# A change to a kernel

A Trainium2 kernel in Tile. Each change is traced through the code before it is run; then its result is given, and at the end why.

## The inputs

From the reference program:

~~~python
D_MODEL = 1024
BATCH = 1
SEQ = 128
DEPTH = 2
DEC_BATCH = 1
DEC_SEQ = 256
PAST_LEN = 128
GRID_W = 64
MLA_HEADS = 6
MLA_NOPE = 64
MLA_ROPE = 32
MLA_QK = MLA_NOPE + MLA_ROPE
MLA_V = 64
Q_LORA = 256
KV_LORA = 128
NA_HEADS = 6
NA_HD = 64
NA_KR = 8
NA_KW = 16
DF_HEADS = 4
DF_HD = 64
DF_QK = 32
MLA_W = MLA_HEADS * MLA_V
NA_W = NA_HEADS * NA_HD
DF_W = DF_HEADS * DF_HD
MIX_W = MLA_W + NA_W + DF_W
SPLIT_SIZES = (Q_LORA, KV_LORA, MLA_ROPE, NA_W, NA_W, NA_W, DF_W, DF_W, DF_W)
IN_COLS = Q_LORA + KV_LORA + MLA_ROPE + 3 * NA_W + 3 * DF_W
D_FF = -(-8 * D_MODEL // (3 * 256)) * 256
ROPE_BASE = 10000.0
EPS = 1e-6
Q_BLOCK = 128
NEG = -1e30
kernel_name = 'hybrid_mla_natten_diff_dit_step'
~~~

The reference program's inputs, by name, type and shape:

~~~text
x_prompt: float32 [1, 128, 1024]
x_sample: float32 [1, 256, 1024]
cache_mla_ckv: float32 [1, 2, 128, 128]
cache_mla_krope: float32 [1, 2, 128, 32]
cache_na_k: float32 [1, 2, 6, 128, 64]
cache_na_v: float32 [1, 2, 6, 128, 64]
cache_df_k: float32 [1, 2, 4, 128, 64]
cache_df_v: float32 [1, 2, 4, 128, 64]
c: float32 [1, 1024]
c_ctx: float32 [1024]
w_mod: float32 [2, 1024, 6144]
b_mod: float32 [2, 6144]
g_mix: float32 [2, 1024]
w_in: float32 [2, 1024, 2336]
g_qa: float32 [2, 256]
w_uq: float32 [2, 256, 576]
g_kva: float32 [2, 128]
w_ukv: float32 [2, 128, 768]
g_mla_q: float32 [2, 96]
g_mla_k: float32 [2, 96]
g_na_q: float32 [2, 64]
g_na_k: float32 [2, 64]
na_rpb: float32 [2, 6, 15, 31]
g_df_q: float32 [2, 32]
g_df_k: float32 [2, 32]
df_lq1: float32 [2, 32]
df_lk1: float32 [2, 32]
df_lq2: float32 [2, 32]
df_lk2: float32 [2, 32]
g_df_sub: float32 [2, 64]
w_out: float32 [2, 1024, 1024]
g_ffn: float32 [2, 1024]
w_gate: float32 [2, 1024, 2816]
w_up: float32 [2, 1024, 2816]
w_down: float32 [2, 2816, 1024]
~~~

## The kernel

This version passes the check below. Parts that the changes do not touch are left out, as marked.

~~~python
import math
from contextlib import ExitStack
import numpy as np
import concourse.bass as bass
import concourse.tile as tile
from concourse import mybir
from concourse._compat import with_exitstack
F32 = mybir.dt.float32
F32R = mybir.dt.float32r
AF = mybir.ActivationFunctionType
ALU = mybir.AluOpType
AX = mybir.AxisListType
P = 128
DM = 1024
KD = DM // P
NT = 384
NL = 256
DEPTH = 2
DFF = 2816
KF = DFF // P
IN_COLS = 2336
# ... lines 22 to 28 stand in the diff
CA_CKV, CA_KR, CA_NAK, CA_NAV, CA_DFK, CA_DFV, CA_W = 0, 128, 160, 544, 928, 1184, 1440
KEY0 = {"P": 0, 0: 128, 1: 256, 2: 384}
@with_exitstack
def trunk(ctx: ExitStack, tc, xT_d, cv_d, pcol_d, prow_d, cache_d, dfk_d, rope_d, bias_d, ident_d,
          w_mod, w_in, w_uq, w_ukv, w_out, w_gate, w_up, w_down, yT_d, new_d):
    nc = tc.nc
    PSUM = bass.MemoryType.PSUM
    cst = ctx.enter_context(tc.tile_pool(name="cst", bufs=1))
    act = ctx.enter_context(tc.tile_pool(name="act", bufs=1))
    par = ctx.enter_context(tc.tile_pool(name="par", bufs=1))
    raw = ctx.enter_context(tc.tile_pool(name="raw", bufs=3))
    wsp = ctx.enter_context(tc.tile_pool(name="wsp", bufs=3))
    sm = ctx.enter_context(tc.tile_pool(name="sm", bufs=4))
    ps_m = ctx.enter_context(tc.tile_pool(name="ps_m", bufs=1, space=PSUM))
    cnt = [0]
    def nm(s):
        cnt[0] += 1
        return f"{s}_{cnt[0]}"
    def bank(pool, tag):
        return pool.tile([P, 512], F32, tag=tag, name=nm(tag))
    pools = {}
    def phase(name, **tags):
        if "es" in pools:
            pools["es"].close()
            pools.clear()
        pools["es"] = e = ExitStack()
        for t, n in tags.items():
            pools[t] = e.enter_context(tc.tile_pool(name=f"ps_{name}_{t}", bufs=n, space=PSUM))
    def acc(tag="a"):
        return bank(pools[tag], tag)
    def small(n):
        return sm.tile([P, 16], F32, tag="small", name=nm("small"), bufs=32)[:, :n]
    def tps():
        return bank(pools["t"], "t")
# ... lines 63 to 74 left out
    ident = cst.tile([P, P], F32, name="ident")
    nc.gpsimd.dma_start(ident, ident_d)
    identr = cst.tile([P, P], F32R, name="identr")
# ... lines 78 to 81 left out
        r = raw.tile([P, 2048], F32, tag="raw", name=nm("raw"))
# ... lines 83 to 92 left out
        hi = wsp.tile([P, 1024], F32R, tag="wh", name=nm("wh"))[:, :a * b].rearrange("p (a b) -> p a b", a=a)
        lo = wsp.tile([P, 1024], F32R, tag="wl", name=nm("wl"))[:, :a * b].rearrange("p (a b) -> p a b", a=a)
        nc.scalar.activation(hi, src, AF.Copy)
        nc.vector.tensor_tensor(lo, src, hi.bitcast(F32), op=ALU.subtract)
# ... lines 97 to 125 left out
    def w_get(*key, ahead=2):
        want = next(i for i, o in enumerate(w_order) if o[0] == key)
        while w_next[0] <= min(want + ahead, len(w_order) - 1):
            k, rk, src, rs, ks, cs, shape = w_order[w_next[0]]
            r = w_raw(rk, src, rs)
            w_ready[k] = split(r[:, ks, cs], shape)
            w_next[0] += 1
        return w_ready.pop(key)
    def mm3(out, sh, sl, mh, ml, first, last):
        nc.tensor.matmul(out, sh, mh, start=first, stop=False)
        nc.tensor.matmul(out, sh, ml, start=False, stop=False)
        nc.tensor.matmul(out, sl, mh, start=False, stop=last)
# ... lines 138 to 150 left out
                t = raw.tile([P, 2, 2, 512], F32, tag="raw", name=nm("raw"))
# ... lines 152 to 162 left out
        nb = n // P
        pt = tps().rearrange("p (b r) -> p b r", r=P)
# ... lines 165 to 180 left out
    def mod_steps(n):
        while n > 0 and mod_q:
            try:
                next(mod_q[0])
                n -= 1
            except StopIteration:
                mod_q.pop(0)
    def mod_until(gen):
        if gen in mod_q:
            for _ in gen:
                pass
            mod_q.remove(gen)
# ... lines 193 to 204 left out
            nc.vector.tensor_tensor(st["acc"], st["acc"], sq, op=ALU.add)
        else:
            st["last"] = sq
    def norm_rstd(st, tag):
        pm = acc(tag)
        for i, sq in enumerate((st["acc"], st["last"])):
            for t in range(3):
                nc.tensor.matmul(pm[:, t:t + 1], sq[:, t * P:(t + 1) * P], ones[:, 0:1],
                                 start=(i == 0 and t == 0), stop=(i == 1 and t == 2))
        ms = small(3)
        nc.vector.tensor_scalar(ms, pm[:, :3], 1.0 / DM, EPS, op0=ALU.mult, op1=ALU.add)
        rs = small(3)
        nc.gpsimd.tensor_tensor(rs, ms, mhalf[:, :3], op=ALU.pow)
        dg = sm.tile([P, 3, P], F32, tag="row", name=nm("dg"), bufs=5)
        for t in range(3):
            nc.vector.tensor_scalar(dg[:, t, :], ident, rs[:, t:t + 1], None, op0=ALU.mult)
        yield
        bc = acc(tag)
        nc.tensor.matmul(bc[:, :NT], ones, dg, start=True, stop=True)
        yield bc[:, :NT]
# ... lines 225 to 243 left out
    def rsqrt(out, in_, eps):
        n = in_.shape[1]
        t = small(16)
        nc.gpsimd.tensor_scalar(t[:, :n], in_, eps, None, op0=ALU.add)
        nc.gpsimd.tensor_tensor(out, t[:, :n], mhalf[:, :n], op=ALU.pow)
    def bc3(ap, n):
        return ap.unsqueeze(2).to_broadcast([P, ap.shape[1], n])
    def bcm(ap, n):
        return ap.unsqueeze(1).to_broadcast([P, n, ap.shape[1]])
    def rot_into(out, x, n, cs, tmp):
        nc.vector.tensor_tensor(tmp, x, bcm(cs[:, 0, :], n), op=ALU.mult)
        for s in range(2):
            o4, x4 = (v.rearrange("p n (h s e) -> p n h s e", h=2, s=2) for v in (out, x))
            c4 = cs[:, 1, :].rearrange("p (h s e) -> p h s e", h=2, s=2)[:, :, s, :]
            nc.vector.tensor_tensor(o4[:, :, :, s, :], x4[:, :, :, 1 - s, :],
                                    c4.unsqueeze(1).to_broadcast([P, n, 2, 8]), op=ALU.mult)
        nc.vector.tensor_tensor(out, out, tmp, op=ALU.add)
# ... lines 261 to 273 stand in the diff
            for h in range(2):
                for _ in mod_set(0, [h * 512, h * 512 + 256, 1024 + h * 512, 1024 + h * 512 + 256], 256):
                    pass
                mod_aff(0, 0, 4 * h, 4 * h + 4)
                norm_apply(0, bc1s, hh, hl, 4 * h, 4 * h + 4)
# ... lines 279 to 285 stand in the diff
                                for k in range(2):
                                    s = slice(t * P, (t + 1) * P)
                                    mm3(z0[ci][t][:, :n], hh[:, kb + k, s], hl[:, kb + k, s], wh[:, k, :], wl[:, k, :],
                                        kb + k == 0, False)
            mod_gens, early = {}, []
            for key in ((0, 1), (0, 2), (1, 0), (1, 1), (1, 2)):
                mod_gens[key] = mod_full(*key, pre=early if key == (1, 1) else ())
                mod_q.append(mod_gens[key])
        es = ExitStack()
        ws = es.enter_context(tc.tile_pool(name=f"ws{l}", bufs=1))
        wk = es.enter_context(tc.tile_pool(name=f"wk{l}", bufs=2))
        def tok(n=576, dt=F32):
            return wk.tile([P, 576], dt, tag="tok", name=nm("tok"), bufs=6)[:, :n]
        def heads(ap, h):
            return ap.rearrange("p (h d) -> p h d", h=h)
        def units(h, dims, dt=F32):
            return (ws.tile([P, 3, NT], dt, tag="qu", name=nm("qu"), bufs=3)[:dims, :h, :],
                    ws.tile([P, 3, 512], dt, tag="ku", name=nm("ku"), bufs=3)[:dims, :h, :])
        dma = nc.sync if l == 0 else nc.gpsimd
        cache = ws.tile([P, 160], F32, name=f"cache{l}")
        dma.dma_start(cache, cache_d[l, :, 0:160])
        prow = par.tile([P, PR_W], F32, tag="prow", name=nm("prow"))
        nc.gpsimd.dma_start(prow, prow_d[l:l + 1, :].to_broadcast([P, PR_W]))
        wuq = ws.tile([P, 2, 576], F32, tag="m1", name=nm("wuq"))
        dma.dma_start(wuq, w_uq[l].rearrange("(k p) c -> p k c", p=P))
        m2 = ws.tile([P, 1536], F32, tag="m2", name=nm("m2"))
        wukv = m2[:, 768:]
        dma.dma_start(wukv, w_ukv[l])
        tabs = {}
        for name, off in (("mq", PR_MQ + 64), ("mk", PR_MK + 64), ("dq", PR_DQ), ("dk", PR_DK)):
            tb = par.tile([P, 2, 2, 32], F32, tag="tab" + name, name=nm("tab"))
# ... lines 317 to 326 left out
        lq = prow[:, PR_L:PR_L + 128].rearrange("p (a b c) -> p a b c", a=2, b=2)
        nc.vector.tensor_tensor(lp, lq[:, :, 0, :], lq[:, :, 1, :], op=ALU.mult)
        ls = small(2)
        nc.vector.tensor_reduce(ls, lp, axis=AX.X, op=ALU.add)
        le = small(2)
        nc.scalar.activation(le, ls, AF.Exp)
        lam = par.tile([P, 1], F32, tag="lam", name=nm("lam"))
        nc.vector.tensor_scalar(lam, le[:, 0:1], le[:, 1:2], lam_init, op0=ALU.subtract, op1=ALU.add)
        nlam = par.tile([P, 1], F32, tag="nlam", name=nm("nlam"))
# ... lines 336 to 348 stand in the diff
            for kb in range(4 if begun else 0, KD, 2):
                wh, wl = w_get("in", l, c0, kb)
                for t in range(3):
                    s = slice(t * P, (t + 1) * P)
                    for k in range(2):
                        mm3(z[t][:, :n], hh[:, kb + k, s], hl[:, kb + k, s], wh[:, k, :], wl[:, k, :],
# ... lines 355 to 371 stand in the diff
            nc.scalar.activation(junk[:, 0, :], src, AF.Square, scale=96.0 ** -0.5, accum_out=ms)
            nc.gpsimd.tensor_scalar(mskr[:, i:i + 1], ms, EPS, None, op0=ALU.add)
            if tab is None:
                nc.vector.tensor_tensor(krt[:, i, :], src, prow[:, PR_MK + 64:PR_MK + 96], op=ALU.mult)
            else:
                rot_into(krt[:, i:i + 1, :], src.unsqueeze(1), 1, tab, junk[:, 1:2, :])
        key_rope(0, cache[:, CA_KR:CA_KR + 32], None)
        def done_a(t, z):
            ms = small(2)
            junk = tok()
            nc.scalar.activation(junk[:, 0:256], z[:, 0:256], AF.Square, scale=1.0 / 16, accum_out=ms[:, 0:1])
            nc.scalar.activation(junk[:, 256:384], z[:, 256:384], AF.Square, scale=128.0 ** -0.5, accum_out=ms[:, 1:2])
            rs = small(2)
            rsqrt(rs, ms, EPS)
            n = tok()
            nc.scalar.activation(n[:, 384:416], z[:, 384:416], AF.Copy)
            nc.vector.tensor_scalar(n[:, 0:256], z[:, 0:256], rs[:, 0:1], None, op0=ALU.mult)
            nc.vector.tensor_scalar(n[:, 256:384], z[:, 256:384], rs[:, 1:2], None, op0=ALU.mult)
            key_rope(1 + t, n[:, 384:416], tabs["mk"][:, t] if t < 2 else None)
            if t == 2:
                nck = tok()
# ... lines 393 to 420 stand in the diff
                nc.scalar.activation(junk[:, :288], zq[:, :288], AF.Square)
                nc.vector.tensor_reduce(ms[:, 3 * c:3 * c + 3], heads(junk[:, :288], 3), axis=AX.X, op=ALU.add)
                zz.append(zq)
            rs = small(6)
            rsqrt(rs, ms, 96 * EPS)
            n = heads(tok(), 6)
            tail = n[:, :, 64:96]
            tmp, tmp2 = (wk.tile([P, 8, 32], F32, tag="rt", name=nm("rt"), bufs=3)[:, :6, :] for _ in range(2))
            for c in range(2):
                hs = slice(3 * c, 3 * c + 3)
                zv = heads(zz[c][:, :288], 3)
                nc.vector.tensor_tensor(n[:, hs, 0:64], zv[:, :, 0:64], bc3(rs[:, hs], 64), op=ALU.mult)
                nc.vector.tensor_tensor(tmp2[:, hs, :], zv[:, :, 64:96], bc3(rs[:, hs], 32), op=ALU.mult)
            if t < 2:
                rot_into(tail, tmp2, 6, tabs["mq"][:, t], tmp)
            else:
                nc.vector.tensor_tensor(tail, tmp2, bcm(prow[:, PR_MQ + 64:PR_MQ + 96], 6), op=ALU.mult)
            heads_T(0, n, t * P, pc[:, PC_MQ:PC_MQ + 1])
        def up_kv(i):
            k0 = KEY0["P"] if i == 0 else KEY0[i - 1]
# ... lines 441 to 447 stand in the diff
                nc.scalar.activation(jv, zv[:, :, 0:64], AF.Square, scale=96.0 ** -0.5)
                nc.vector.tensor_reduce(ms[:, 3 * c:3 * c + 3], jv, axis=AX.X, op=ALU.add)
                nc.scalar.activation(vm[:, i, 3 * c:3 * c + 3, :], zv[:, :, 64:128], AF.Copy)
                zz.append(zv)
            rs = small(6)
            rsqrt(rs, ms, mskr[:, i:i + 1])
            n = heads(tok(), 6)
            for c in range(2):
# ... lines 456 to 545 stand in the diff
                for q, k, own in maps:
                    nk = k.shape[1]
                    if own or not self.banks:
                        ps = acc("s")[:, :NT if nk == NT else NL].rearrange("p (n k) -> p n k", k=nk)
                        self.banks.append([ps, 0])
                    ps, n = self.banks[-1]
# ... lines 552 to 557 stand in the diff
                for ps, n in self.banks:
                    nc.vector.tensor_reduce(self.mx[:, i:i + n], ps[:, :n, :], axis=AX.X, op=ALU.max, negate=True)
                    i += n
            def exps(self):
                self.su = small(self.n)
                self.e = []
                for ps, n in self.banks:
                    nk = ps.shape[2]
                    for j in range(n):
                        i = len(self.e)
                        if nk == NT or i == 0:
                            t = e_tile()
                        self.e.append(t if nk == NT else t[:, i * nk:(i + 1) * nk])
                        nc.scalar.activation(self.e[i], ps[:, j, :], AF.Exp, bias=self.mx[:, i:i + 1],
                                             accum_out=self.su[:, i:i + 1])
            def norm(self):
                r = small(self.n)
                nc.vector.reciprocal(r, self.su)
                for i, e in enumerate(self.e):
                    nc.vector.tensor_scalar(e, e, r[:, i:i + 1], None, op0=ALU.mult)
            def transpose(self):
# ... lines 579 to 600 stand in the diff
            def __init__(self, pair):
                self.pair = pair
# ... lines 603 to 616 stand in the diff
                                         start=(b == 0), stop=(b == 2), tile_position=(0, 64 * i))
# ... lines 618 to 639 stand in the diff
                nc.vector.scalar_tensor_tensor(c, self.su[:, 0:1], nlam, self.r[:, 1:2], op0=ALU.mult, op1=ALU.mult)
                e1, e2 = self.e
# ... lines 642 to 808 stand in the diff
        sh2 = mods[l][:, 24:32, :]
        nc.scalar.activation(fh[:, :, NT:], sh2, AF.Copy)
        nc.vector.tensor_tensor(fl[:, :, NT:], sh2, fh[:, :, NT:].bitcast(F32), op=ALU.subtract)
        rb = ff.tile([P, NT], F32, name=f"rb{l}")
        uh = ff.tile([P, KF, NT], F32R, name=f"uh{l}")
        ul = ff.tile([P, KF, NT], F32R, name=f"ul{l}")
        waiting = []
        for m in range(KF):
            pos = []
            for sub in range(2):
                wh, wl = w_get("gu", l, m, sub)
                po = acc()
# ... lines 821 to 823 left out
            waiting.append((m, pos))
# ... lines 825 to 845 left out
        if l + 1 < DEPTH:
            for i in range(2):
                early.append(act.tile([P, 2048], F32, tag=("hh", "hl")[i], name=nm("early")))
                nc.gpsimd.dma_start(early[i], mod_rows(l + 1, i, 2048))
        nst = {}
        for m in range(KD):
            po = acc()
            for kb in (0, 6, 11, 17):
                wh, wl = w_get("down", l, m, kb)
# ... lines 855 to 864 left out
        if l + 1 < DEPTH:
# ... lines 866 to 872 left out
            hh = act.tile([P, KD, NT], F32R, tag="hh", name=nm("hh"))
            hl = act.tile([P, KD, NT], F32R, tag="hl", name=nm("hl"))
# ... lines 875 to 877 left out
def _bias_index():
    p = np.arange(P)
    half, cq = p // GRID_W, p % GRID_W
# ... lines 881 to 897 left out
def kernel(**inputs):
# ... lines 899 to 901 left out
    L = DEPTH
# ... lines 903 to 911 left out
    prow = np.concatenate([a["g_mla_q"], a["g_mla_k"], a["g_na_k"], a["g_df_q"], a["g_df_k"], a["g_kva"],
                           a["df_lq1"], a["df_lk1"], a["df_lq2"], a["df_lk2"]], axis=1)
# ... lines 914 to 922 left out
    bias = rpb[:, :, _bias_index()].transpose(0, 2, 1, 3, 4)
# ... lines 924 to 932 left out
    outs = {"yT": (P, KD, NT), "newc": (L, P, CA_W)}
    nc = bacc.Bacc("TRN2", target_bir_lowering=False, num_devices=1)
    arrays, args = {}, []
    for n, v in feeds.items():
        v = np.ascontiguousarray(v)
        arrays[f"in_{n}"] = v
        args.append(nc.dram_tensor(f"in_{n}", v.shape, mybir.dt.from_np(v.dtype), kind="ExternalInput").ap())
    for n, s in outs.items():
        args.append(nc.dram_tensor(f"out_{n}", s, F32, kind="ExternalOutput").ap())
# ... lines 942 to 953 left out
~~~

## The check

Each version is built for the chip and then run in the instruction-level simulator with its race detector on. The run must end, and the outputs must be finite and agree with the reference within bounds. A version can fail by a data race, a semaphore race, a deadlock, NaN or inf, wrong values, a read of memory that it has not written, or a refusal by the build. The simulator fills memory that was never written with NaN and refuses most reads of bytes that still belong to an earlier tile. Tile gives a tile its slot at its first write; tiles of one tag take their slots in the order in which the code first writes them, while other ready work may be reordered; a deadlock over slots is found when the kernel is built. The race detector takes semaphore waits and drains, with what follows from them, as order. Queue order serves between TensorE's matmuls and transposes, except in the row-tile case below; on another engine it does not order a compute instruction's write after an earlier compute instruction's read, whatever the distance. It also counts as data races, when nothing orders them, two engines on one PSUM bank and 32-partition quadrant, reads included; two matmuls from different row tiles of one tiling mode into one bank and quadrant; and two Pool instructions in which different Q7 cores both read or both write the same 16 partitions, the cores being counted from each operand's start partition. A wait on an engine's compute instruction covers its earlier compute instructions. Most reads of SBUF or PSUM bytes last written under another tensor's name are refused, padding included.

## Change 1, to the kernel above

~~~diff
--- before.py
+++ after.py
@@ -22,7 +22,7 @@
 EPS = 1e-6
 NEG = -1e30
 GRID_W = 64
-CHUNKS = ((0, 416), (416, 384), (800, 384), (1184, 384), (1568, 512), (2080, 256))
+CHUNKS = ((0, 416), (1568, 512), (2080, 256), (416, 384), (800, 384), (1184, 384))
 PC_BMOD, PC_GMIX, PC_GFFN, PC_GQA, PC_GKVA, PC_NAQ, PC_NAK, PC_SUB, PC_MQ, PC_MK, PC_W = (
     0, 48, 56, 64, 66, 67, 68, 69, 70, 71, 72)
 PR_MQ, PR_MK, PR_NAK, PR_DQ, PR_DK, PR_KVA, PR_L, PR_W = 0, 96, 192, 256, 288, 320, 448, 576
@@ -261,13 +261,13 @@
     w_plan()
     for l in range(DEPTH):
         pc = pcol[l]
-        phase(f"in{l}", z=4, u=2, t=1)
+        phase(f"in{l}", z=3, s=2, o=1, t=1)
         if l == 0:
             nst = {}
             for k in range(KD):
                 norm_add(nst, k)
             bc1s = sm.tile([P, NT], F32, tag="row", name="bc1s", bufs=5)
-            nc.scalar.activation(bc1s, list(norm_rstd(nst, "u"))[1], AF.Copy)
+            nc.scalar.activation(bc1s, list(norm_rstd(nst, "s"))[1], AF.Copy)
             hh = act.tile([P, KD, NT], F32R, tag="hh", name=nm("hh"))
             hl = act.tile([P, KD, NT], F32R, tag="hl", name=nm("hl"))
             z0 = {}
@@ -279,7 +279,7 @@
                 if h == 0:
                     for ci in range(2):
                         c0, n = CHUNKS[ci]
-                        z0[ci] = [acc("z" if ci == 0 or t == 0 else "u") for t in range(3)]
+                        z0[ci] = [acc(("zzz", "sso")[ci][t]) for t in range(3)]
                         for kb in (0, 2):
                             wh, wl = w_get("in", 0, c0, kb, ahead=1 if (ci, kb) < (1, 2) else 0)
                             for t in range(3):
@@ -336,13 +336,14 @@
         nc.vector.tensor_scalar(nlam, lam, -1.0, None, op0=ALU.mult)
         subg = par.tile([P, 1], F32, tag="subg", name=nm("subg"))
         nc.vector.tensor_scalar(subg, pc[:, PC_SUB:PC_SUB + 1], 1.0 - lam_init, None, op0=ALU.mult)
-        todo = []
-        def pump(n):
-            for _ in range(n):
-                if todo:
-                    todo.pop(0)()
-        slot = [0]
-        def g1(ci, done, every, most=100):
+        due = [0]
+        n_mod = 22 if l == 0 else 19
+        def fill(n, of):
+            due[0] += n
+            while due[0] >= of:
+                due[0] -= of
+                mod_steps(1)
+        def g1(ci, done):
             c0, n = CHUNKS[ci]
             begun = l == 0 and ci < 2
             z = z0[ci] if begun else [acc("z") for _ in range(3)]
@@ -355,17 +356,15 @@
                             kb + k == 0, kb + k == KD - 1)
                     if kb == KD - 2:
                         done(t, z[t])
-                    slot[0] += 1
-                    if slot[0] % every == 0 and most:
-                        pump(1)
-                        most -= 1
+                if ci:
+                    fill(1, 2)
         cqT = m2[:, :768].rearrange("p (k t) -> p k t", k=2)
         ckT = ws.tile([P, 512], F32, name=f"ckT{l}")
         krt = ws.tile([P, 4, 32], F32, name=f"krt{l}")
         mskr = ws.tile([P, 4], F32, name=f"mskr{l}")
         nc.vector.tensor_copy(ckT[:, 0:P], cache[:, CA_CKV:CA_CKV + P])
         mla = [units(3, 96) for _ in range(2)]
-        vm = ws.tile([P, 4, 6, 64], F32, name=f"vm{l}")
+        vm = ws.tile([P, 4, 6, 64], F32, tag="v", name=f"vm{l}")
         def key_rope(i, src, tab):
             junk = wk.tile([P, 8, 32], F32, tag="rt", name=nm("rt"), bufs=3)
             ms = small(1)
@@ -393,28 +392,25 @@
                 nc.gpsimd.tensor_tensor(nck[:, 0:P], n[:, 256:384], prow[:, PR_KVA:PR_KVA + P], op=ALU.mult)
                 nc.gpsimd.tensor_copy(nck[:, P:P + 32], n[:, 384:416])
                 nc.gpsimd.dma_start(new_d[l, :, CA_CKV:CA_KR + 32], nck[:, 0:P + 32])
-            def transposes():
-                pt = tps()
-                for j in range(3):
-                    nc.tensor.transpose(pt[:, j * P:(j + 1) * P], n[:, j * P:(j + 1) * P], ident)
-                for j in range(2):
-                    nc.scalar.activation(cqT[:, j, t * P:(t + 1) * P], pt[:, j * P:(j + 1) * P], AF.Copy,
-                                         scale=pc[:, PC_GQA + j:PC_GQA + j + 1])
-                nc.scalar.activation(ckT[:, KEY0[t]:KEY0[t] + P], pt[:, 256:384], AF.Copy, scale=pc[:, PC_GKVA:PC_GKVA + 1])
-            todo.append(transposes)
+            pt = tps()
+            for j in range(3):
+                nc.tensor.transpose(pt[:, j * P:(j + 1) * P], n[:, j * P:(j + 1) * P], ident)
+            for j in range(2):
+                nc.scalar.activation(cqT[:, j, t * P:(t + 1) * P], pt[:, j * P:(j + 1) * P], AF.Copy,
+                                     scale=pc[:, PC_GQA + j:PC_GQA + j + 1])
+            nc.scalar.activation(ckT[:, KEY0[t]:KEY0[t] + P], pt[:, 256:384], AF.Copy, scale=pc[:, PC_GKVA:PC_GKVA + 1])
         def heads_T(which, n, c0, col):
-            def half(j):
+            for j in range(2):
                 pt = tps()[:96, :NT].rearrange("p (h t) -> p h t", h=3)
                 for h in range(3):
                     nc.tensor.transpose(pt[:, h, :], n[:, 3 * j + h, :], ident)
                 nc.scalar.activation(mla[j][which][:, :, c0:c0 + P], pt, AF.Copy, scale=col[:96, :])
-            todo[1:1] = [lambda: half(0), lambda: half(1)]
         def up_q(t):
             s = slice(t * P, (t + 1) * P)
             zz = []
             ms = small(6)
             for c in range(2):
-                zq = acc("u")
+                zq = acc("s")
                 for k in range(2):
                     nc.tensor.matmul(zq[:, :288], cqT[:, k, s], wuq[:, k, c * 288:(c + 1) * 288], start=(k == 0), stop=(k == 1))
                 junk = tok()
@@ -441,7 +437,7 @@
             zz = []
             ms = small(6)
             for c in range(2):
-                zk = acc("u")
+                zk = acc("s")
                 nc.tensor.matmul(zk[:, :384], ckT[:, k0:k0 + P], wukv[:, c * 384:(c + 1) * 384], start=True, stop=True)
                 zv = heads(zk[:, :384], 3)
                 jv = heads(tok(192), 3)
@@ -456,90 +452,15 @@
                 nc.vector.tensor_tensor(n[:, 3 * c:3 * c + 3, 0:64], zz[c][:, :, 0:64], bc3(rs[:, 3 * c:3 * c + 3], 64), op=ALU.mult)
             nc.vector.tensor_tensor(n[:, :, 64:96], bcm(krt[:, i, :], 6), bc3(rs, 32), op=ALU.mult)
             heads_T(1, n, k0, pc[:, PC_MK:PC_MK + 1])
-        g1(0, done_a, 100)
-        for f, i in ((up_kv, 0), (up_q, 0), (up_kv, 1), (up_q, 1), (up_kv, 2), (up_q, 2), (up_kv, 3)):
-            todo += [lambda f=f, i=i: f(i), lambda: None]
-        qTn, kTn = units(3, P)
-        vn = ws.tile([P, 4, 6, 64], F32, name=f"vn{l}")
-        dma.dma_start(kTn[:, :, 0:P], cache_d[l, :, CA_NAK:CA_NAK + 384].rearrange("p (a b) -> p a b", a=3))
-        dma.dma_start(vn[:, 0].rearrange("p h d -> p (h d)"), cache_d[l, :, CA_NAV:CA_NAV + 384])
-        def done_n(which):
-            def done(t, z):
-                junk = tok(384)
-                nc.scalar.activation(junk, z[:, :384], AF.Square, scale=1.0 if which == 0 else 0.125)
-                ms = small(6)
-                nc.vector.tensor_reduce(ms, heads(junk, 6), axis=AX.X, op=ALU.add)
-                rs = small(6)
-                rsqrt(rs, ms, 64 * EPS if which == 0 else EPS)
-                n = tok(384)
-                nc.vector.tensor_tensor(heads(n, 6), heads(z[:, :384], 6), bc3(rs, 64), op=ALU.mult)
-                if which == 1 and t == 2:
-                    nk = tok(384)
-                    nc.gpsimd.tensor_tensor(heads(nk, 6), heads(n, 6), bcm(prow[:, PR_NAK:PR_NAK + 64], 6), op=ALU.mult)
-                    nc.gpsimd.dma_start(new_d[l, :, CA_NAK:CA_NAK + 384], nk)
-                def transposes():
-                    pt = tps()[:, :NT].rearrange("p (h t) -> p h t", h=3)
-                    for j in range(3):
-                        nc.tensor.transpose(pt[:, j, :], n[:, j * P:(j + 1) * P], ident)
-                    if which == 0:
-                        nc.scalar.activation(qTn[:, :, t * P:(t + 1) * P], pt, AF.Copy, scale=pc[:, PC_NAQ:PC_NAQ + 1])
-                    else:
-                        nc.scalar.activation(kTn[:, :, KEY0[t]:KEY0[t] + P], pt, AF.Copy, scale=pc[:, PC_NAK:PC_NAK + 1])
-                todo.insert(min(t + 1, len(todo)), transposes)
-            return done
-        g1(1, done_n(0), 1 if l == 0 else 2, 3 if l == 0 else 100)
-        g1(2, done_n(1), 2)
-        def done_nv(t, z):
-            nc.scalar.activation(vn[:, 1 + t].rearrange("p h d -> p (h d)"), z[:, :384], AF.Copy)
-            if t == 2:
-                nc.gpsimd.dma_start(new_d[l, :, CA_NAV:CA_NAV + 384], vn[:, 3].rearrange("p h d -> p (h d)"))
-        g1(3, done_nv, 2)
-        dfo = []
-        def done_d(t, z):
-            if not dfo:
-                pump(len(todo))
-                dfo.append(ws.tile([P, 3, 16, 32], F32, tag="m2", name=nm("dfo")))
-            junk = tok(512)
-            nc.scalar.activation(junk[:, :256], z[:, :256], AF.Square)
-            nc.scalar.activation(junk[:, 256:], z[:, 256:], AF.Square, scale=32.0 ** -0.5)
-            ms = small(16)
-            nc.vector.tensor_reduce(ms, heads(junk, 16), axis=AX.X, op=ALU.add)
-            rs = small(16)
-            rsqrt(rs[:, 0:8], ms[:, 0:8], 32 * EPS)
-            rsqrt(rs[:, 8:16], ms[:, 8:16], EPS)
-            n = heads(tok(512), 16)
-            nc.vector.tensor_tensor(n, heads(z, 16), bc3(rs, 32), op=ALU.mult)
-            for i, (tb, off) in enumerate((("dq", PR_DQ), ("dk", PR_DK))):
-                hs = slice(8 * i, 8 * i + 8)
-                if t < 2:
-                    tmp = wk.tile([P, 8, 32], F32, tag="rt", name=nm("rt"), bufs=3)
-                    rot_into(dfo[0][:, t, hs, :], n[:, hs, :], 8, tabs[tb][:, t], tmp)
-                else:
-                    nc.vector.tensor_tensor(dfo[0][:, t, hs, :], n[:, hs, :], bcm(prow[:, off:off + 32], 8), op=ALU.mult)
-            if t == 2:
-                nc.gpsimd.dma_start(new_d[l, :, CA_DFK:CA_DFK + 256], dfo[0][:, t, 8:16, :].rearrange("p h d -> p (h d)"))
-        g1(4, done_d, 1)
-        vd = ws.tile([P, 4, 4, 64], F32, tag="m1", name=nm("vd"))
-        nc.gpsimd.dma_start(vd[:, 0].rearrange("p h d -> p (h d)"), cache_d[l, :, CA_DFV - 256:CA_DFV])
-        def done_dv(t, z):
-            nc.scalar.activation(vd[:, 1 + t].rearrange("p h d -> p (h d)"), z[:, :256], AF.Copy)
-            if t == 2:
-                nc.gpsimd.dma_start(new_d[l, :, CA_DFV:CA_DFV + 256], vd[:, 3].rearrange("p h d -> p (h d)"))
-        g1(5, done_dv, 1)
-        pump(len(todo))
-        phase(f"at{l}", s=4, o=1, t=2)
-        later, now = {}, [0]
-        def after(n, f):
-            later.setdefault(now[0] + n, []).append(f)
-        oh = act.tile([P, KD, NT], F32R, tag="hh", name=nm("oh"))
-        ol = act.tile([P, KD, NT], F32R, tag="hl", name=nm("ol"))
+        ox = [act.tile([P, n, NT], F32R, tag=t, name=nm(t)) for t, n in (("oxh", 3), ("oxl", 3))]
+        o_hl = {kt: [x[:, kt, :] for x in ox] for kt in range(3)}
         def blocks_T(e):
             pt = tps()[:, :len(e) * P].rearrange("p (b t) -> p b t", t=P)
             for b, x in enumerate(e):
                 nc.tensor.transpose(pt[:, b, :], x, ident)
             return pt
-        def e_tile():
-            return wk.tile([P, NT], F32, tag="e", name=nm("e"), bufs=6)
+        def e_tile(tag="e", bufs=6):
+            return wk.tile([P, NT], F32, tag=tag, name=nm(tag), bufs=bufs)
         class Step:
             def scores(self, maps):
                 self.banks = []
@@ -552,6 +473,8 @@
                     nc.tensor.matmul(ps[:, n, :], q, k, start=True, stop=True)
                     self.banks[-1][1] += 1
                 self.n = len(maps)
+            def bias(self):
+                pass
             def maxima(self):
                 self.mx = small(self.n)
                 i = 0
@@ -579,22 +502,28 @@
                 self.pt = blocks_T([e[:, b:b + P] for e in self.e for b in range(0, e.shape[1], P)])
             def out(self):
                 pass
-            def finish(self):
-                pass
+            def run(self):
+                self.s()
+                self.bias()
+                self.maxima()
+                self.exps()
+                self.norm()
+                self.transpose()
+                self.evac()
+                self.out()
         class Lat(Step):
             def __init__(self, pair, i, t):
                 self.pair, self.i, self.t = pair, i, t
             def s(self):
                 p = self.pair
-                if self.i == 0 and self.t == 0:
-                    p["pT"] = [wk.tile([P, 3, NL], F32, tag="pT", name=nm("pT"), bufs=4) for _ in range(2)]
+                if self.t == 0:
+                    p["pT"].append(wk.tile([P, 3, NL], F32, tag="pT", name=nm("pT"), bufs=3))
                 self.scores([(p["q"][self.i][:, self.t * P:(self.t + 1) * P], p["k"][self.i][:, 0:NT], True)])
-            def m(self):
+            def bias(self):
                 if "bias" in self.pair:
                     u0 = 2 - 2 * self.t
                     ps = self.banks[0][0][:, 0, P:NT]
                     nc.vector.tensor_tensor(ps, ps, self.pair["bias"][self.i][:, u0:u0 + 4, :].rearrange("p u c -> p (u c)"), op=ALU.add)
-                self.maxima()
             def evac(self):
                 nc.scalar.activation(self.pair["pT"][self.i][:, :, self.t * P:(self.t + 1) * P], self.pt, AF.Copy)
         class Own(Step):
@@ -603,14 +532,12 @@
             def s(self):
                 p = self.pair
                 self.scores([(p["q"][i][:, NL:NT], p["k"][i][:, NT:512], i == 0 or "bias" in p) for i in range(2)])
-            def m(self):
-                self.maxima()
             def evac(self):
-                self.pTc = wk.tile([P, 2, P], F32, tag="pTc", name=nm("pTc"))
+                self.pTc = e_tile()[:, :NL].rearrange("p (i t) -> p i t", i=2)
                 nc.scalar.activation(self.pTc, self.pt, AF.Copy)
             def out(self):
                 p = self.pair
-                self.po = po = acc("o")
+                po = acc("o")
                 for b in range(3):
                     for i in range(2):
                         nc.tensor.matmul(po[64 * i:64 * i + 64, 0:NL], p["v"][:, b, p["h"] + i, :], p["pT"][i][:, b, :],
@@ -618,22 +545,89 @@
                 for i in range(2):
                     nc.tensor.matmul(po[64 * i:64 * i + 64, NL:NT], p["v"][:, 3, p["h"] + i, :], self.pTc[:, i, :],
                                      start=True, stop=True, tile_position=(0, 64 * i))
-            def finish(self):
-                kt = self.pair["kt"]
-                nc.scalar.activation(oh[:, kt, :], self.po[:, :NT], AF.Copy)
-                nc.vector.tensor_tensor(ol[:, kt, :], self.po[:, :NT], oh[:, kt, :].bitcast(F32), op=ALU.subtract)
-        dfu, ready, outs = {}, {}, {}
+                oh, ol = o_hl[p["kt"]]
+                nc.scalar.activation(oh, po[:, :NT], AF.Copy)
+                nc.vector.tensor_tensor(ol, po[:, :NT], oh.bitcast(F32), op=ALU.subtract)
+        def pair(kt, qs, ks, v, h0, biased):
+            p = {"kt": kt, "q": qs, "k": ks, "v": v, "h": h0, "pT": []}
+            if biased:
+                p["bias"] = [wk.tile([P, 6, 64], F32, tag="bias", name=nm("bias")) for _ in range(2)]
+                for i in range(2):
+                    nc.sync.dma_start(p["bias"][i], bias_d[l, :, h0 + i])
+            return [Lat(p, i, t) for i in range(2) for t in range(2)] + [Own(p)]
+        up_kv(0)
+        g1(0, done_a)
+        for t in range(3):
+            up_kv(1 + t)
+            up_q(t)
+        for j in range(3):
+            hs = [2 * j, 2 * j + 1]
+            for step in pair(j, [mla[h // 3][0][:, h % 3, :] for h in hs], [mla[h // 3][1][:, h % 3, :] for h in hs], vm, 2 * j, False):
+                step.run()
+        dfo = ws.tile([P, 3, 16, 32], F32, tag="m2", name=nm("dfo"))
+        def done_d(t, z):
+            junk = tok(512)
+            nc.scalar.activation(junk[:, :256], z[:, :256], AF.Square)
+            nc.scalar.activation(junk[:, 256:], z[:, 256:], AF.Square, scale=32.0 ** -0.5)
+            ms = small(16)
+            nc.vector.tensor_reduce(ms, heads(junk, 16), axis=AX.X, op=ALU.add)
+            rs = small(16)
+            rsqrt(rs[:, 0:8], ms[:, 0:8], 32 * EPS)
+            rsqrt(rs[:, 8:16], ms[:, 8:16], EPS)
+            n = heads(tok(512), 16)
+            nc.vector.tensor_tensor(n, heads(z, 16), bc3(rs, 32), op=ALU.mult)
+            for i, (tb, off) in enumerate((("dq", PR_DQ), ("dk", PR_DK))):
+                hs = slice(8 * i, 8 * i + 8)
+                if t < 2:
+                    tmp = wk.tile([P, 8, 32], F32, tag="rt", name=nm("rt"), bufs=3)
+                    rot_into(dfo[:, t, hs, :], n[:, hs, :], 8, tabs[tb][:, t], tmp)
+                else:
+                    nc.vector.tensor_tensor(dfo[:, t, hs, :], n[:, hs, :], bcm(prow[:, off:off + 32], 8), op=ALU.mult)
+            if t == 2:
+                nc.gpsimd.dma_start(new_d[l, :, CA_DFK:CA_DFK + 256], dfo[:, t, 8:16, :].rearrange("p h d -> p (h d)"))
+        g1(1, done_d)
+        vd = ws.tile([P, 4, 4, 64], F32, tag="m1", name=nm("vd"))
+        nc.gpsimd.dma_start(vd[:, 0].rearrange("p h d -> p (h d)"), cache_d[l, :, CA_DFV - 256:CA_DFV])
+        def done_dv(t, z):
+            nc.scalar.activation(vd[:, 1 + t].rearrange("p h d -> p (h d)"), z[:, :256], AF.Copy)
+            if t == 2:
+                nc.gpsimd.dma_start(new_d[l, :, CA_DFV:CA_DFV + 256], vd[:, 3].rearrange("p h d -> p (h d)"))
+        g1(2, done_dv)
+        def df_unit(h):
+            qd, kd = units(2, P, F32R)
+            kc = tok(256).rearrange("p (a t) -> p a t", a=2)
+            for i in range(4):
+                nc.sync.dma_start(kc[32 * i:32 * i + 32], dfk_d[l, :, 2 * h:2 * h + 2, :])
+            nc.scalar.activation(kd[:, :, 0:P], kc, AF.Copy)
+            nc.vector.tensor_tensor(kd[64:, :, 0:P], kc[64:], kd[64:, :, 0:P].bitcast(F32), op=ALU.subtract)
+            for t in range(3):
+                src = dfo[:, t].rearrange("p (i a) d -> p i a d", i=2)[:, :, 2 * h:2 * h + 2, :]
+                both = tok(576, F32R)
+                sts = []
+                for i in range(2):
+                    st = (both[:, :320], both[:, 320:])[i].rearrange("p (a s d) -> p a s d", a=2, d=32)
+                    sts.append(st)
+                    sb = src[:, i].unsqueeze(2).to_broadcast([P, 2, 2, 32])
+                    nc.scalar.activation(st[:, :, 0:2, :], sb, AF.Copy)
+                    nc.gpsimd.tensor_tensor(st[:, :, 2:4, :], sb, st[:, :, 0:2, :].bitcast(F32), op=ALU.subtract)
+                    if i == 0:
+                        nc.scalar.activation(st[:, :, 4, :], src[:, 0], AF.Copy)
+                pt = tps().rearrange("p (i a t) -> p i a t", i=2, a=2)
+                for i in range(2):
+                    for a in range(2):
+                        w = sts[i][:, a, 1 - i:5 - i, :].rearrange("p s d -> p (s d)")
+                        nc.tensor.matmul(pt[:, i, a, :], w, identr, start=True, stop=True)
+                nc.scalar.activation(qd[:, :, t * P:(t + 1) * P], pt[:, 0], AF.Copy)
+                nc.vector.tensor_copy(kd[:, :, KEY0[t]:KEY0[t] + P], pt[:, 1])
+            return qd, kd
         class Diff(Step):
-            def __init__(self, h, t, st):
-                self.h, self.t, self.st = h, t, st
+            def __init__(self, h, t, unit, don):
+                self.h, self.t, self.unit, self.don = h, t, unit, don
             def s(self):
-                assert not ready[self.h]
-                qd, kd = dfu[self.h]
+                qd, kd = self.unit
                 t = self.t
                 kr = slice(0, NT) if t < 2 else slice(NT, 512)
                 self.scores([(qd[:, a, t * P:(t + 1) * P], kd[:, a, kr], t < 2) for a in range(2)])
-            def m(self):
-                self.maxima()
             def norm(self):
                 self.r, c = small(2), small(1)
                 nc.vector.reciprocal(self.r, self.su)
@@ -642,167 +636,93 @@
                 nc.vector.scalar_tensor_tensor(e1, e2, c, e1, op0=ALU.mult, op1=ALU.add)
                 self.e = [e1]
             def evac(self):
-                self.p = wk.tile([P, 3, NL], F32, tag="pT", name=nm("pTd"), bufs=4)[:, :self.pt.shape[1], :P]
+                nb = self.pt.shape[1]
+                self.p = e_tile()[:, :nb * P].rearrange("p (b t) -> p b t", t=P)
                 nc.scalar.activation(self.p, self.pt, AF.Copy)
             def out(self):
-                self.po = acc("o")[:, :64]
+                po = acc("o")[:, :64]
                 nb = self.p.shape[1]
                 for b in range(nb):
-                    nc.tensor.matmul(self.po, self.p[:, b, :], vd[:, b if self.t < 2 else 3, self.h, :],
+                    nc.tensor.matmul(po, self.p[:, b, :], vd[:, b if self.t < 2 else 3, self.h, :],
                                      start=(b == 0), stop=(b == nb - 1))
-            def finish(self):
-                t, st, h = self.t, self.st, self.h
-                if t == 0:
-                    st["n"] = wk.tile([P, 192], F32, tag="don", name=nm("don"))
-                nc.scalar.activation(st["n"][:, t * 64:(t + 1) * 64], self.po, AF.Copy, scale=self.r[:, 0:1])
-                if t < 2:
-                    return
-                rs = small(3)
-                ms = small(3)
-                def squares():
-                    junk = tok(192)
-                    nc.scalar.activation(junk, st["n"], AF.Square, scale=0.125)
-                    nc.vector.tensor_reduce(ms, heads(junk, 3), axis=AX.X, op=ALU.add)
-                    rsqrt(rs, ms, EPS)
-                def scaled():
-                    if h % 2 == 0:
-                        outs[h // 2] = wk.tile([P, NT], F32, tag="dn", name=nm("dn"), bufs=1)
-                    nc.vector.tensor_tensor(outs[h // 2].rearrange("p (t i d) -> p t i d", t=3, i=2)[:, :, h % 2, :],
-                                            heads(st["n"], 3), bc3(rs, 64), op=ALU.mult)
-                def last():
-                    n = outs[h // 2]
-                    pt = blocks_T([n[:, b:b + P] for b in range(0, NT, P)]).rearrange("p b t -> p (b t)")
-                    kt = 6 + h // 2
-                    nc.scalar.activation(oh[:, kt, :], pt, AF.Copy, scale=subg)
-                    nc.vector.scalar_tensor_tensor(ol[:, kt, :], pt, subg, oh[:, kt, :].bitcast(F32),
-                                                   op0=ALU.mult, op1=ALU.subtract)
-                after(1, squares)
-                after(3, scaled)
-                if h % 2:
-                    after(5, last)
-        def df_unit(h):
-            qd, kd = dfu[h] = units(2, P, F32R)
-            kc = tok(256).rearrange("p (a t) -> p a t", a=2)
-            for i in range(4):
-                nc.sync.dma_start(kc[32 * i:32 * i + 32], dfk_d[l, :, 2 * h:2 * h + 2, :])
-            ready[h] = 4
-            def cached():
-                nc.scalar.activation(kd[:, :, 0:P], kc, AF.Copy)
-                nc.vector.tensor_tensor(kd[64:, :, 0:P], kc[64:], kd[64:, :, 0:P].bitcast(F32), op=ALU.subtract)
-                ready[h] -= 1
-            sts = {}
-            def parts(t):
-                src = dfo[0][:, t].rearrange("p (i a) d -> p i a d", i=2)[:, :, 2 * h:2 * h + 2, :]
-                both = tok(576, F32R)
-                for i in range(2):
-                    st = sts[t, i] = (both[:, :320], both[:, 320:])[i].rearrange("p (a s d) -> p a s d", a=2, d=32)
-                    sb = src[:, i].unsqueeze(2).to_broadcast([P, 2, 2, 32])
-                    nc.scalar.activation(st[:, :, 0:2, :], sb, AF.Copy)
-                    nc.gpsimd.tensor_tensor(st[:, :, 2:4, :], sb, st[:, :, 0:2, :].bitcast(F32), op=ALU.subtract)
-                    if i == 0:
-                        nc.scalar.activation(st[:, :, 4, :], src[:, 0], AF.Copy)
-            def stack(t):
-                pt = tps().rearrange("p (i a t) -> p i a t", i=2, a=2)
-                for i in range(2):
-                    for a in range(2):
-                        w = sts[t, i][:, a, 1 - i:5 - i, :].rearrange("p s d -> p (s d)")
-                        nc.tensor.matmul(pt[:, i, a, :], w, identr, start=True, stop=True)
-                def evac():
-                    nc.scalar.activation(qd[:, :, t * P:(t + 1) * P], pt[:, 0], AF.Copy)
-                    nc.vector.tensor_copy(kd[:, :, KEY0[t]:KEY0[t] + P], pt[:, 1])
-                    ready[h] -= 1
-                after(1, evac)
+                nc.scalar.activation(self.don[:, self.t * 64:(self.t + 1) * 64], po, AF.Copy, scale=self.r[:, 0:1])
+        dn = [e_tile("dn", 2) for _ in range(2)]
+        du = {h: df_unit(h) for h in range(2)}
+        qTn, kTn = units(3, P)
+        dma.dma_start(kTn[:, :, 0:P], cache_d[l, :, CA_NAK:CA_NAK + 384].rearrange("p (a b) -> p a b", a=3))
+        for h in range(4):
+            don = wk.tile([P, 192], F32, tag="don", name=nm("don"))
             for t in range(3):
-                after(t, lambda t=t: parts(t))
-                after(4 + t, lambda t=t: stack(t))
-            after(3, cached)
-        def pair(kt, qs, ks, v, h0, biased):
-            p = {"kt": kt, "q": qs, "k": ks, "v": v, "h": h0}
-            if biased:
-                p["bias"] = [wk.tile([P, 6, 64], F32, tag="bias", name=nm("bias")) for _ in range(2)]
-                for i in range(2):
-                    nc.sync.dma_start(p["bias"][i], bias_d[l, :, h0 + i])
-            return [Lat(p, i, t) for i in range(2) for t in range(2)] + [Own(p)]
-        def mla_pair(j):
-            hs = [2 * j, 2 * j + 1]
-            return pair(j, [mla[h // 3][0][:, h % 3, :] for h in hs], [mla[h // 3][1][:, h % 3, :] for h in hs], vm, 2 * j, False)
-        def na_pair(j):
+                Diff(h, t, du[h], don).run()
+            if h + 2 < 4:
+                du[h + 2] = df_unit(h + 2)
+            rs = small(3)
+            ms = small(3)
+            junk = tok(192)
+            nc.scalar.activation(junk, don, AF.Square, scale=0.125)
+            nc.vector.tensor_reduce(ms, heads(junk, 3), axis=AX.X, op=ALU.add)
+            rsqrt(rs, ms, EPS)
+            nc.vector.tensor_tensor(dn[h // 2].rearrange("p (t i d) -> p t i d", t=3, i=2)[:, :, h % 2, :],
+                                    heads(don, 3), bc3(rs, 64), op=ALU.mult)
+        vn = ws.tile([P, 4, 6, 64], F32, tag="v", name=f"vn{l}")
+        dma.dma_start(vn[:, 0].rearrange("p h d -> p (h d)"), cache_d[l, :, CA_NAV:CA_NAV + 384])
+        def done_n(which):
+            def done(t, z):
+                junk = tok(384)
+                nc.scalar.activation(junk, z[:, :384], AF.Square, scale=1.0 if which == 0 else 0.125)
+                ms = small(6)
+                nc.vector.tensor_reduce(ms, heads(junk, 6), axis=AX.X, op=ALU.add)
+                rs = small(6)
+                rsqrt(rs, ms, 64 * EPS if which == 0 else EPS)
+                n = tok(384)
+                nc.vector.tensor_tensor(heads(n, 6), heads(z[:, :384], 6), bc3(rs, 64), op=ALU.mult)
+                if which == 1 and t == 2:
+                    nk = tok(384)
+                    nc.gpsimd.tensor_tensor(heads(nk, 6), heads(n, 6), bcm(prow[:, PR_NAK:PR_NAK + 64], 6), op=ALU.mult)
+                    nc.gpsimd.dma_start(new_d[l, :, CA_NAK:CA_NAK + 384], nk)
+                pt = tps()[:, :NT].rearrange("p (h t) -> p h t", h=3)
+                for j in range(3):
+                    nc.tensor.transpose(pt[:, j, :], n[:, j * P:(j + 1) * P], ident)
+                if which == 0:
+                    nc.scalar.activation(qTn[:, :, t * P:(t + 1) * P], pt, AF.Copy, scale=pc[:, PC_NAQ:PC_NAQ + 1])
+                else:
+                    nc.scalar.activation(kTn[:, :, KEY0[t]:KEY0[t] + P], pt, AF.Copy, scale=pc[:, PC_NAK:PC_NAK + 1])
+            return done
+        g1(3, done_n(0))
+        g1(4, done_n(1))
+        def done_nv(t, z):
+            nc.scalar.activation(vn[:, 1 + t].rearrange("p h d -> p (h d)"), z[:, :384], AF.Copy)
+            if t == 2:
+                nc.gpsimd.dma_start(new_d[l, :, CA_NAV:CA_NAV + 384], vn[:, 3].rearrange("p h d -> p (h d)"))
+        g1(5, done_nv)
+        phase(f"at{l}", s=4, o=1, t=2)
+        oa = [act.tile([P, KD - 3, NT], F32R, tag=t, name=nm("o")) for t in ("hh", "hl")]
+        o_hl.update({kt: [x[:, kt - 3, :] for x in oa] for kt in range(3, KD)})
+        for j in range(3):
             sl = [slice(64 * i, 64 * i + 64) for i in range(2)]
-            return pair(3 + j, [qTn[s, j, :] for s in sl], [kTn[s, j, :] for s in sl], vn, 2 * j, True)
-        def diff_head(h):
-            st = {}
-            return [Diff(h, t, st) for t in range(3)]
-        order = [(mla_pair, j, i) for j in range(3) for i in range(5)]
-        ds = [(diff_head, h, i) for h in range(4) for i in range(3)]
-        ns = [(na_pair, j, i) for j in range(3) for i in range(5)]
-        for i in range(15):
-            order.append(ns[i])
-            order += ds[12 * i // 15:12 * (i + 1) // 15]
-        n_steps = len(order)
-        first = {h: order.index((diff_head, h, 0)) for h in range(4)}
-        for h in range(4):
-            at = (8, 12)[h] if h < 2 else order.index((diff_head, h - 2, 2)) - 3
-            assert at + 8 <= first[h], (h, at, first[h])
-            after(at, lambda h=h: df_unit(h))
-        head_start = {}
-        def out_part(m, po, k0, k1):
-            if m not in head_start:
-                head_start[m] = (po, w_get("out", l, m, 0, ahead=1))
-            po, (wh, wl) = head_start[m]
-            ks = [0, 1, 2, 3, 4, 6, 7, 5]
-            for k in range(k0, k1):
-                mm3(po[:, :NT], wh[:, ks[k], :], wl[:, ks[k], :], oh[:, ks[k], :], ol[:, ks[k], :], k == 0, k == KD - 1)
-            return po
-        made, steps = {}, []
-        n_mod = 22 if l == 0 else 19
-        due = 0
-        with ExitStack():
-            i = 0
-            while i < n_steps + 4 or later:
-                now[0] = i
-                if i < n_steps:
-                    f, a, b = order[i]
-                    if (f, a) not in made:
-                        made[f, a] = f(a)
-                    steps.append(made[f, a][b])
-                    steps[i].s()
-                if 3 <= i < n_steps + 3:
-                    steps[i - 3].transpose()
-                if 4 <= i < n_steps + 4:
-                    steps[i - 4].out()
-                if 2 <= i < n_steps + 2:
-                    steps[i - 2].norm()
-                if i < n_steps:
-                    steps[i].m()
-                if 3 <= i < n_steps + 3:
-                    steps[i - 3].evac()
-                if i < n_steps:
-                    steps[i].exps()
-                if 4 <= i < n_steps + 4:
-                    steps[i - 4].finish()
-                while i in later:
-                    for f in later.pop(i):
-                        f()
-                while due < min(n_mod, n_mod * (i + 3) // n_steps):
-                    mod_steps(1)
-                    due += 1
-                i += 1
-                if i == n_steps:
-                    mod_until(mod_gens[(l, 1)])
-                    mod_until(mod_gens[(l, 2)])
-                if n_steps <= i < n_steps + 3:
-                    out_part(0, bank(ps_m, "m") if i == n_steps else None, 2 * (i - n_steps), 2 * (i - n_steps) + 2)
-            out_part(0, None, 6, 7)
+            for step in pair(3 + j, [qTn[s, j, :] for s in sl], [kTn[s, j, :] for s in sl], vn, 2 * j, True):
+                step.run()
+                fill(n_mod - 10, 15)
+            if j < 2:
+                pt = blocks_T([dn[j][:, b:b + P] for b in range(0, NT, P)]).rearrange("p b t -> p (b t)")
+                oh, ol = o_hl[6 + j]
+                nc.scalar.activation(oh, pt, AF.Copy, scale=subg)
+                nc.vector.scalar_tensor_tensor(ol, pt, subg, oh.bitcast(F32), op0=ALU.mult, op1=ALU.subtract)
+        mod_until(mod_gens[(l, 1)])
+        mod_until(mod_gens[(l, 2)])
         es.close()
         es = ExitStack()
         ff = es.enter_context(tc.tile_pool(name=f"ff{l}", bufs=1))
         fh = ff.tile([P, KD, NT + 2], F32R, name=f"fh{l}")
         fl = ff.tile([P, KD, NT + 2], F32R, name=f"fl{l}")
+        phase(f"ff{l}", a=6, t=1)
         nst = {}
         for m in range(KD):
-            if m == 1:
-                phase(f"ff{l}", a=6, t=1)
-            po = out_part(m, None, 7, KD) if m < 1 else out_part(m, acc(), 0, KD)
+            po = acc()
+            wh, wl = w_get("out", l, m, 0)
+            ks = [0, 1, 2, 6, 7, 3, 4, 5]
+            for i, k in enumerate(ks):
+                mm3(po[:, :NT], wh[:, k, :], wl[:, k, :], *o_hl[k], i == 0, i == KD - 1)
             gated(l, m, po, 16)
             gain_split(l, m, fh, fl)
             norm_add(nst, m)
~~~

### Trace

1. Hunks in order.
- `CHUNKS` reordered: MLA, DF qk (1568, 512), DF v (2080, 256), then three NA chunks of 384.
- Input phase becomes `z=3, s=2, o=1, t=1`, and `norm_rstd` uses tag `s`.
- `z0[ci]` takes tags `"zzz"` for ci 0 and `"sso"` for ci 1.
- `todo`/`pump`/`slot` are replaced by `due`/`fill`, and `g1` loses its pump arguments. `vm` gets tag `v`.
- `done_a` and `heads_T` transpose at once. `up_q` and `up_kv` use `acc("s")` in place of `acc("u")`.
- The NA/DF block is moved. New `ox` tiles (`oxh`, `oxl`, 3×NT) and an `o_hl` map appear; `e_tile` takes a tag.
- `Step.run` executes one step serially. `Own.out` evacuates itself, and `pTc` and the Diff `p` come from tag `e`.
- Order is now `up_kv(0)`, `g1(0)`, `up_kv`/`up_q`, MLA pairs, `g1(1)`, `g1(2)`, Diff heads, `g1(3..5)`, phase `at`, NA pairs, out projection.
- `vn` shares tag `v`, `dn` has 2 buffers, `oa` takes tags `hh`/`hl` with 5 k-tiles.

2. PSUM count. `ps_m` holds 1 bank. Input phase 3+2+1+1 = 7, so 8 in all. `at` is 4+1+2 = 7, plus 1 is 8. `ff` is 6+1 = 7, plus 1 is 8. A partition has 8 banks, so each phase fits.

3. SBUF. Added: `ox` 2·3·384·4 = 9216 B, and a second `dn` 1536 B. Removed: one of `vm`/`vn` 6144 B, one `pT` 3072 B, `pTc` 2·1024 B. Net is −512 B while `ws` and `wk` are open, so space does not tighten there on the printed lines.

4. New names. `oa` has KD−3 = 5 tiles, indexed by kt−3 = 0..4. `o_hl` covers 0..2 from `ox`, and 3..7 from `oa`. Writers: MLA pairs kt 0..2, NA 3..5, DF 6..7. `ks = [0, 1, 2, 6, 7, 3, 4, 5]` visits each once. The last NA pair writes kt 5 before the out projection. `mm3(..., *o_hl[k], i == 0, i == KD - 1)` passes seven operands, as `mm3` takes.

5. Shared SBUF tags. Does `oa` on `hh` overwrite `hh` too early? Its first write follows `g1(5)`, the last reader of `hh`, in code order, so the release precedes it. `vn` on `v` follows the last MLA `Own.out`, which reads `vm`. `vd` on `m1` follows `up_q(2)`. `dfo` on `m2` follows the last `up_kv`/`up_q`. Units: `ku` is first written in the order mla0, mla1, df0, df1, kTn, df2, df3 over three slots. df1 takes mla0's slot, kTn mla1's, df2 df0's after head 0's steps, df3 df1's. `qu` is alike with qTn last. None of these waits on later code.

6. PSUM tag `s` with 2 slots, layer 0. `norm_rstd(nst, "s")` takes two tiles in turn, `pm` and `bc`; both are read and freed. Then in the `h == 0` pass:
`z0[ci] = [acc(("zzz", "sso")[ci][t]) for t in range(3)]`.
For ci 0 the three tiles fill all of `z`. For ci 1, tiles t=0 and t=1 fill both `s` slots and t=2 fills the only `o` slot. `mm3(z0[ci][t][:, :n], ... kb + k == 0, False)` writes them for kb 0 and 2, leaving the groups open.
When are these three tiles read and released? `z = z0[ci] if begun else ...` hands them to `g1(1, done_d)`, which adds kb 4 and 6 and then calls `done_d`. A release waits for all accessors of the tile, those of `done_d` included.

7. What takes `s` between? The printed sequence is `up_kv(0)`, `g1(0, done_a)`, then `up_kv(1 + t)` and `up_q(t)` for t 0..2, then 15 MLA steps, then `g1(1, done_d)`. The first act of `up_kv(0)` is:
`zk = acc("s")`
`nc.tensor.matmul(zk[:, :384], ckT[:, k0:k0 + P], wukv[...], start=True, stop=True)`.
That matmul is the first write of a further `s` tile. Both slots belong to `z0[1][0]` and `z0[1][1]`. It must wait for `z0[1][0]` to be released.
In the old kernel the two tiles in `u` met no such demand: `g1(1, done_n(0), 1 if l == 0 else 2, 3 if l == 0 else 100)` limited pumping to three `todo` entries in layer 0 before chunk 1 was done, and the first three were `done_a`'s transposes, which use `t`. That limit is removed here.

8. Could reordering rescue it, running `g1(1)` ahead of `up_kv(0)`? Its matmuls need `hh`/`hl` and weights, so they might move early. The release also needs `done_d(0, z[0])`, whose readers of z include
`nc.scalar.activation(junk[:, :256], z[:, :256], AF.Square)`, with `junk = tok(512)`, and
`nc.vector.tensor_tensor(n, heads(z, 16), bc3(rs, 32), op=ALU.mult)`, with n also a `tok`.
Tag `tok` is first written in code order. `up_kv(0)` writes `jv = heads(tok(192), 3)` from `zv`, a view of `zk`, earlier in code. So `done_d`'s `junk` cannot be first written until `jv` has been. `jv` needs the `zk` matmul, that matmul needs an `s` slot, and the slot needs `done_d` to have read z.
The circle is: `zk` → release of `z0[1][0]` → `junk` of `done_d` → `jv` of `up_kv(0)` → `zk`. Six `tok` buffers do not open it, as the order of first writes binds, not the count.

9. Does the same hold for `o`? `Own.out` calls `acc("o")` in the MLA pairs, before `done_d(2, z[2])` frees `z0[1][2]`. `o` has one slot. That is a second circle of the same form, met later.

10. Is the condition certain to occur? `begun = l == 0 and ci < 2` is always true for chunks 0 and 1 of layer 0, and `z0[1]` has already been written for kb 0 and 2. Layer 1 takes z from tag `z`, so its `s` is free; but layer 0 comes first.

11. Remaining places, briefly. Diff with t < 2 uses two `s` banks, both freed by `exps`, so a serial run fits. Own for MLA and Diff with t = 2 packs two score blocks into one bank with closed groups, which is harmless. NA Own, with 64-partition row tiles, gets a bank each through `"bias" in p`. `pTc` is 256 of an `e` tile's 384 columns; Diff's `p` is at most 3·128 = 384. `both` splits 320 + 256 = 576, giving s = 5 and 4, and the slices `1 - i:5 - i` stay within. `w_plan`'s order is left out, so its agreement with the new chunk order cannot be judged here.

12. Weighing. Shapes, bank totals and SBUF reuse hold on the printed lines. The slot circle on `s` is independent of timing: in layer 0 `up_kv(0)` asks for an `s` bank while both hold open groups that only `g1(1)`, seven projections and three attention pairs later, can close. The forecast is a deadlock over slots, found when the kernel is built, before any value is computed.

Verdict before the run: it deadlocks (chance of passing: 3 in 100).

### Result

The version deadlocked.

~~~text
DeadlockException: Deadlock detected!
Tile prow_1136_5591 (needed by I-5592, InstDMACopy from kernel.py::308) is waiting for a slot of tag 'prow' of pool 'par' (bufs=1); all of that tag's slots are held by prow_54_421.
Tile vd_318_1236 (needed by I-1237, InstDMACopy from kernel.py::590) is waiting for a slot of tag 'm1' of pool 'ws0' (bufs=1); all of that tag's slots are held by wuq_55_423.
Tile bias_644_2454 (needed by I-2456, InstDMACopy from kernel.py::556) is waiting for a slot of tag 'bias' of pool 'wk0' (bufs=2); all of that tag's slots are held by bias_602_2325, bias_603_2326.
Tile subg_1148_5623 (needed by I-5624, InstTensorScalarPtr from kernel.py::338) is waiting for a slot of tag 'subg' of pool 'par' (bufs=1); all of that tag's slots are held by subg_66_453.
Tile s_76_472 (needed by I-473, InstMatmult from kernel.py::441) is waiting for a slot of tag 's' of pool 'ps_in0_s' (bufs=2); all of that tag's slots are held by s_38_291, s_39_292.
Tile z_319_1238 (needed by I-1247, InstMatmult from kernel.py::135) is waiting for a slot of tag 'z' of pool 'ps_in0_z' (bufs=3); all of that tag's slots are held by z_27_236, z_28_237, z_29_238.
Tile wh_325_1265 (needed by I-1267, InstActivation from kernel.py::95) is waiting for a slot of tag 'wh' of pool 'wsp' (bufs=3); all of that tag's slots are held by wh_290_1120, wh_292_1142, wh_323_1243.
Tile raw_526_1945 (needed by I-1946, InstDMACopy from kernel.py::89) is waiting for a slot of tag 'raw' of pool 'raw' (bufs=3); all of that tag's slots are held by raw_322_1241, raw_328_1293, raw_521_1899.
If the tiles on a line above must be live at the same time, raise bufs= for their tag or give some of them another tag.
  line 862, in kernel: with tile.TileContext(nc, schedule_with_timeline_sim=True) as tc:
~~~

## Trying a fix

Steps 7 and 8 found this fault. `s_76_472`, wanted by I-473 at line 441, is the first `zk` of `up_kv(0)`; its holders `s_38_291` and `s_39_292` are `z0[1][0]` and `z0[1][1]`. The `o` circle of step 9 needs mending too.

~~~diff
--- before.py
+++ after.py
@@ -280,5 +280,5 @@
                     for ci in range(2):
                         c0, n = CHUNKS[ci]
-                        z0[ci] = [acc(("zzz", "sso")[ci][t]) for t in range(3)]
+                        z0[ci] = [acc(("sso", "zzz")[ci][t]) for t in range(3)]
                         for kb in (0, 2):
                             wh, wl = w_get("in", 0, c0, kb, ahead=1 if (ci, kb) < (1, 2) else 0)
@@ -556,6 +556,6 @@
                     nc.sync.dma_start(p["bias"][i], bias_d[l, :, h0 + i])
             return [Lat(p, i, t) for i in range(2) for t in range(2)] + [Own(p)]
+        g1(0, done_a)
         up_kv(0)
-        g1(0, done_a)
         for t in range(3):
             up_kv(1 + t)
~~~

Chunk 0 now holds both `s` banks and `o`, and `g1(0, done_a)` frees them before `up_kv(0)` and the MLA steps ask. Chunk 1 keeps its open sums in `z`, which nothing else takes before `g1(1, done_d)`. Bank totals and weight order are unchanged. The remaining risk is a hidden second fault: `fill` now runs modulation steps while `t` has one slot, and `w_plan` is not printed. Passing is likelier than not. Chance of passing: 80 in 100.

The patched version passed the check.

The run confirms the two hunks together, and `w_plan`'s order with them; neither was tested alone, and the patched version was not run on a chip. The patch cures the fault. It gives up the place of `up_kv(0)` ahead of `g1(0, done_a)`, and layer 0's three `z` banks stay held through the MLA steps. With chunk 1 finished before `up_kv(0)`, `dfo` would ask for `m2` while that one buffer still holds `wukv` and `cqT`.

## Why change 1 failed

The case turns on a stated Tile rule: tiles of one tag are first written in code order, so the code that finishes a begun group and frees its bank cannot run ahead of an earlier tile that waits for that bank, where it needs a tile of a tag whose earlier first write depends on the waiting one. Here `junk` of `done_d` comes behind `jv` of `up_kv(0)`. Before the change, the limit of three pumps in `g1(1, ...)` kept `up_kv` behind the end of chunk 1 in layer 0, and the begun groups held tags `z` and `u` until then.

On a chip. The build stops while the instructions are being ordered, so no program exists and nothing reaches a chip.

The trace in hindsight. The forecast of a deadlock was right, and steps 6 to 8 decided it. Step 9 errs in "a second circle of the same form": the MLA steps first-write no `tok`, so the `tok` order of step 8 cannot close it. `done_d`'s `ms = small(16)`, which comes behind the `small` tiles of all 15 MLA steps, could close it instead. No run tested that circle alone: the message has no line for `o`, and in the patched version `g1(0, done_a)` frees `o` before the pairs. The trace did not note that `z0[0]` is stuck as well, since the `tok` tiles of `done_a` come behind `jv`. Step 11 left `w_plan`'s order open; the failing run did not settle it, and the passing run shows that it serves the new chunk order.

To carry over. When a change moves the code that finishes PSUM groups begun early, list the slots those groups hold and look for earlier lines in code order that first write another tile of the same tag with no slot left; where there is one, check whether tags such as `tok` or `small` stop the finishing code from running ahead.
